# A change to a kernel

A Trainium2 kernel in Tile. Each change is traced through the code before it is run; then its result is given, and at the end why.

## The inputs

From the reference program:

~~~python
D_MODEL = 1024
BATCH = 1
SEQ = 128
DEPTH = 1
DEC_BATCH = 1
DEC_SEQ = 1024
PAST_LEN = 128
GRID_W = 64
D_RNN = 1024
RG_BLOCKS = 16
RG_BW = D_RNN // RG_BLOCKS
CONV_W = 4
RG_C = 8.0
ML_HEADS = 4
ML_DIM = 1024
ML_HD = ML_DIM // ML_HEADS
CHUNK = 64
D_FF = 4 * D_MODEL
ALPHA = (2 * DEPTH) ** 0.25
BETA = (8 * DEPTH) ** -0.25
LN_EPS = 1e-5
IN_SIZES = [D_RNN, D_RNN, ML_DIM, ML_DIM, ML_DIM, ML_DIM, 2 * D_MODEL, 2 * ML_HEADS, 2 * ML_HEADS]
D_IN = sum(IN_SIZES)
kernel_name = "bidir_rglru_mlstm_prefix_diffusion_step"
~~~

The reference program's inputs, by name, type and shape:

~~~text
x_prompt: float32 [1, 128, 1024]
x_sample: float32 [1, 1024, 1024]
state_rglru_h: float32 [1, 1, 2, 1024]
state_mlstm_C: float32 [1, 1, 2, 4, 256, 256]
state_mlstm_n: float32 [1, 1, 2, 4, 256]
state_mlstm_m: float32 [1, 1, 2, 4]
c: float32 [1, 1024]
c_ctx: float32 [1024]
w_ada: float32 [1, 1024, 6144]
b_ada: float32 [1, 6144]
w_in: float32 [1, 1024, 8208]
rg_conv_w: float32 [1, 4, 1024]
rg_conv_b: float32 [1, 1024]
rg_wa: float32 [1, 2, 16, 64, 64]
rg_ba: float32 [1, 2, 1024]
rg_wx: float32 [1, 2, 16, 64, 64]
rg_bx: float32 [1, 2, 1024]
rg_lambda: float32 [1, 2, 1024]
w_rg_proj: float32 [1, 1024, 1024]
ml_b_igate: float32 [1, 2, 4]
ml_b_fgate: float32 [1, 2, 4]
ml_gn_g: float32 [1, 1024]
w_ml_proj: float32 [1, 1024, 1024]
b_merge: float32 [1, 2048]
w_out: float32 [1, 1024, 1024]
ln_g: float32 [1, 2, 1024]
ln_b: float32 [1, 2, 1024]
w_fc: float32 [1, 1024, 4096]
b_fc: float32 [1, 4096]
w_proj: float32 [1, 4096, 1024]
b_proj: float32 [1, 1024]
~~~

## The kernel

This version passes the check below. Parts that the changes do not touch are left out, as marked.

~~~python
import numpy as np
import concourse.bass as bass
import concourse.tile as tile
from concourse import mybir
from contextlib import ExitStack
from concourse.bass_isa import ReduceOp
from concourse.masks import make_identity
F = mybir.dt.float32
R = mybir.dt.float32r
AF = mybir.ActivationFunctionType
OP = mybir.AluOpType
PSUM = bass.MemoryType.PSUM
DRAM = bass.MemoryType.DRAM
D = 1024
KT = 8
T = 1152
NT = 9
C = 384
NC = 3
# ... lines 20 to 23 left out
ALPHA = 2.0 ** 0.25
# ... lines 25 to 33 left out
class Kern:
    GM = [[0, 1, 2], [3, 4, 5], [6, 7, 8], [9, 10, 11], [12, 13, 14, 15]]
    def __init__(self, tc, I, O):
        self.tc, self.nc, self.I, self.O = tc, tc.nc, I, O
        self.sides = []
    def pool(self, st, name, bufs=1, space=None, **k):
        if space is None:
            return st.enter_context(self.tc.tile_pool(name=name, bufs=bufs, reuse_waits="tile", **k))
        if space == PSUM:
            return st.enter_context(self.tc.tile_pool(name=name, bufs=bufs, space=space, reuse_waits="tile", **k))
        return st.enter_context(self.tc.tile_pool(name=name, bufs=bufs, space=space, **k))
# ... lines 45 to 49 left out
            s = self.ring.tile([128, 1024], F, name="ws", tag="ws", bufs=2)
# ... lines 51 to 53 left out
    def split(self, hi, lo, x, eng=None):
        self.nc.scalar.activation(hi, x, AF.Copy)
        (eng or self.nc.vector).tensor_tensor(lo, x, hi.bitcast(F), OP.subtract)
# ... lines 57 to 68 left out
    def w_next(self, key, ahead=2):
# ... lines 70 to 74 left out
    def tick(self, n=1):
        for _ in range(n):
            for g in list(self.sides):
                if next(g, True):
                    self.sides.remove(g)
    def drain(self, g):
        while g in self.sides:
            if next(g, True):
                self.sides.remove(g)
    def pj(self):
        return self.ps.tile([128, 512], F, name="pj", tag="pj", bufs=self.npj)
    def xb(self):
        return self.ps.tile([128, 512], F, name="xb", tag="xb", bufs=self.nxb)
    def mm3(self, out, ah, al, bh, bl, first, last, onto=False):
        mm = self.nc.tensor.matmul
        mm(out, lhsT=ah, rhs=bh, start=first, stop=False, skip_group_check=onto)
        mm(out, lhsT=ah, rhs=bl, start=False, stop=False, skip_group_check=onto)
        mm(out, lhsT=al, rhs=bh, start=False, stop=last, skip_group_check=onto)
    def group(self, w, c):
        ps = self.pj()
# ... lines 95 to 98 left out
    def hilo(self, c):
        if self.X is None:
            self.X = [self.actv.tile([128, KT, T], R, name=n, tag=n) for n in ("hi", "lo")]
# ... lines 102 to 106 left out
    def ln_stats(self, x):
        nc = self.nc
        st = self.small.tile([128, 2, 6], F, name="st", tag="st", bufs=3)
        mv = self.small.tile([128, 4], F, name="mv", tag="mv", bufs=4)
# ... lines 111 to 116 left out
    def normalise(self, out, x, mv):
        self.nc.scalar.activation(out, x, AF.Identity, scale=mv[:, 2:3], bias=mv[:, 3:4])
    def build(self):
        nc, tc, I = self.nc, self.tc, self.I
        win = lambda d: (("in", d), I["w_in"][d])
        seq = []
        for h in range(HEADS):
# ... lines 124 to 127 left out
            seq += [win(48 + i) for i in self.GM[h]]
        seq += [win(0)]
        for d in range(8):
            seq += ([win(d)] if d else []) + [win(8 + d)]
        seq += [win(48 + i) for i in self.GM[4]]
        seq += [(("ml", d), I["w_ml"][d]) for d in range(8)] + [(("rg", d), I["w_rg"][d]) for d in range(8)]
        seq += [(("out", i), I["w_out"][i]) for i in (6, 7)]
        seq += [(("fc", i), I["w_fc"][i]) for i in range(4)]
        self.seq, self.nd, self.ns, self.nu, self.stg, self.blk = seq, 0, 0, 0, {}, {}
        self.lo_pool = False
        with ExitStack() as st:
            st.enter_context(tc.manual_schedule())
            self.dram = self.pool(st, "dram", space=DRAM)
            self.gm_d = [self.dram.tile([128, T], F, name=f"gm{i}") for i in range(16)]
            self.hml_d = [self.dram.tile([128, T], F, name=f"hml{i}") for i in range(8)]
            self.xr_d = self.dram.tile([128, T], F, name="xr_d")
            self.a_d = self.dram.tile([36, T], F, name="a_d")
            self.dc_d = self.dram.tile([36, NT], F, name="dc_d")
# ... lines 146 to 152 stand in the diff
            self.actv = self.pool(st, "actv")
            self.X = None
            self.consts()
            with ExitStack() as s1:
                self.heads(s1)
            with ExitStack() as s1:
                hrp = self.pool(s1, "hr")
                self.HR = [hrp.tile([128, 2, T], F, name=f"hr{i}", tag=f"hr{i}") for i in range(4)]
                with ExitStack() as s2:
                    self.rg(s2)
                with ExitStack() as s2:
                    self.branches(s2, hrp)
            with ExitStack() as s1:
                self.ps = self.pool(s1, "ps4", space=PSUM)
                with ExitStack() as s2:
                    self.ffn1(s2)
                self.ffn2(s1)
# ... lines 170 to 187 left out
    def startup(self, st):
        nc, I = self.nc, self.I
        p = self.pool(st, "start")
        self.ps = ps = self.pool(st, "ps0", space=PSUM)
# ... lines 192 to 209 left out
        acc = [[ps.tile([128, 512], F, name=f"st{i}{c}") for c in range(NC - i)] for i in range(2)]
        tp = ps.tile([128, 16, 2], F, name="tp")
        def ln(t):
            mv = self.ln_stats(xs[t])
# ... lines 214 to 226 left out
        def ada(j):
# ... lines 228 to 235 left out
        def ada_row(j):
            row = p.tile([2, 256], F, name="row", tag="row", bufs=5)
            nc.scalar.activation(row, mods[j], AF.Copy)
            mods[j] = row
        def ada_cols(j):
            row = mods.pop(j)
# ... lines 242 to 283 left out
        self.first = [self.w_next(("in", 24), 1), self.w_next(("in", 25), 0)]
# ... lines 285 to 301 left out
    def gate_rows(self, p):
        nc, O = self.nc, self.O
        row = lambda n: p.tile([128, T], F, name=n, tag=n)
        G = self.G
        LF, Fr, M, A, R1, R2, MR = (row(n) for n in ("LF", "Fr", "M", "A", "R1", "R2", "MR"))
# ... lines 307 to 313 left out
        tiles = lambda x: x.rearrange("p (n t) -> p n t", t=128)
# ... lines 315 to 319 left out
        nc.scalar.activation(A[f], A[f], AF.Exp, scale=-1.0)
        yield
        nc.scalar.activation(A[f], A[f], AF.Ln, bias=self.ones[f, 0:1])
# ... lines 323 to 363 left out
        for i, X in enumerate((R1, R2)):
            for t0 in range(0, NT, 4):
# ... lines 366 to 369 left out
                src = tp[:, :n * 128].rearrange("p (t a b) -> p t a b", a=4, b=32)[:, :, :, 0:4]
                nc.scalar.activation(self.col[:, t0:t0 + n, i].rearrange("p t (a b) -> p t a b", b=4), src, AF.Copy)
                yield
    def rates(self):
# ... lines 374 to 377 left out
        s, s2, q, e = (sm[:, i, :] for i in range(4))
# ... lines 379 to 383 left out
        nc.vector.tensor_tensor(s2, s, s, OP.mult)
        nc.vector.tensor_scalar(q, s2, 1.0 / 19, None, op0=OP.mult)
        for n in (17, 15, 13, 11, 9, 7, 5, 3):
            nc.vector.scalar_tensor_tensor(q, q, 1.0 / n, s2, OP.add, OP.mult)
        nc.vector.scalar_tensor_tensor(q, q, 1.0, s, OP.add, OP.mult)
        nc.vector.tensor_scalar(q, q, 2.0, None, op0=OP.mult)
# ... lines 390 to 401 stand in the diff
                    nc.sync.dma_start(w, I["w_ada2"][k, :, s])
                else:
                    nc.sync.dma_start(w[0:1, :], I["b_ada2"][:, s])
                yield
                if k in (1, 3) and late:
                    late.pop(0)()
                for j in range(2):
                    if k == 0:
                        nc.vector.tensor_scalar(acc[j], w, self.sc[:, k, j:j + 1], None, op0=OP.mult)
                    elif k < KT:
                        nc.vector.scalar_tensor_tensor(acc[j], w, self.sc[:, k, j:j + 1], acc[j], OP.mult, OP.add)
                    else:
                        nc.vector.tensor_tensor(acc[j][0:1, :], acc[j][0:1, :], w[0:1, :], OP.add)
                        nc.gpsimd.partition_all_reduce(acc[j], acc[j], channels=128, reduce_op=ReduceOp.add)
                        late.append(lambda j=j, i=i, a=acc[j]: nc.sync.dma_start(
                            self.mod_d[i // 2][j][:, (i % 2) * 512:(i % 2 + 1) * 512], a[0:1, :]))
        yield
        for f in late:
            yield
            f()
    def heads(self, st):
        nc, I = self.nc, self.I
        self.npj, self.nxb = 2, 6
        pko = self.pko = self.pool(st, "ko")
        ko = lambda name: pko.tile([128, 2, T], F, name=name, tag="ko", bufs=2)
# ... lines 427 to 430 left out
        self.ps = self.pool(st, "ps1", space=PSUM)
# ... lines 432 to 444 left out
        for h in range(HEADS):
# ... lines 446 to 456 left out
            ws = [self.w_next(("v", h, i), 1) for i in range(2 if h else 3)]
# ... lines 458 to 476 left out
            if h == 0:
# ... lines 478 to 494 left out
                ada = self.ada_rest(self.pb, range(6))
# ... lines 496 to 500 left out
            E = [[pb.tile([128, 2, 128], R, name="E", tag=f"E{d}{t}") for t in range(NT)] for d in range(2)]
# ... lines 502 to 573 left out
            if h == HEADS - 1:
                self.drain(ada)
# ... lines 576 to 606 left out
        ps = self.group(w, c)
        s = pool.tile([128, C], F, name="gs", tag="gs", bufs=2)
        nc.scalar.activation(s, ps, AF.Identity, bias=self.pk("bm", g))
        nc.scalar.dma_start(self.gm_d[g][:, c * C:(c + 1) * C], s)
    def recur(self, h, Q, V, Kt, E, Cst, CS, dcy, fill):
        nc, pb, O = self.nc, self.pb, self.O
        self.hst = self.small.tile([128, NT, 6], F, name="hst", tag="hst", bufs=2)
        order = [[0] + list(range(1, NT)), [0] + list(range(NT - 1, 0, -1))]
        steps = [(d, order[d][s]) for s in range(NT) for d in range(2)]
        H = self.H = {}
# ... lines 617 to 632 left out
        for i, (d, t) in enumerate(steps):
# ... lines 634 to 667 left out
            else:
                H[t] = pb.tile([128, 2, 128], F, name="H", tag=f"E{d}{t}").rearrange("p a t -> p (a t)")
# ... lines 670 to 679 left out
    def finalize(self, h):
        nc, pb = self.nc, self.pb
        H, hst, oT = self.H, self.hst, self.oT
        mv = self.small.tile([128, NT, 2], F, name="hmv", tag="hmv")
# ... lines 684 to 705 left out
    def rg(self, st):
        nc, I, O = self.nc, self.I, self.O
        self.npj, self.nxb = 2, 0
        self.ps = self.pool(st, "ps2", space=PSUM)
# ... lines 710 to 719 left out
        def proj(d):
            if d == 0:
                nc.sync.dma_start(XP[:, 2:130], self.xr_d[:, 0:128])
                nc.sync.dma_start(lat(XP)[:, :, 2:66], self.xr_d[:, 128:T].rearrange("p (r w) -> p r w", w=64))
            else:
                w = self.w_next(("in", d))
            for c in range(NC if d else 0):
                ps = self.group(w, c)
                if c == 0:
                    nc.scalar.activation(XP[:, 2:130], ps[:, 0:128], AF.Copy)
                    nc.scalar.activation(lat(XP)[:, 0:4, 2:66], ps[:, 128:384].rearrange("p (r w) -> p r w", w=64), AF.Copy)
                else:
                    r0 = 6 * c - 2
                    nc.scalar.activation(lat(XP)[:, r0:r0 + 6, 2:66], ps.rearrange("p (r w) -> p r w", w=64), AF.Copy)
                self.tick()
            xc = p.tile([128, XW + 1], F, name="xc", tag="xc", bufs=1)
            cw = lambda k: self.pk("conv_w", k * 8 + d)
            nc.vector.tensor_scalar(xc[:, :NF], flat(0, NF), cw(0), self.pk("conv_b", d), OP.mult, OP.add)
            nc.vector.scalar_tensor_tensor(xc[:, :NF], flat(1, NF), cw(1), xc[:, :NF], OP.mult, OP.add)
            nc.vector.scalar_tensor_tensor(xc[:, :NF], flat(2, NF), cw(2), xc[:, :NF], OP.mult, OP.add)
            x = p.tile([128, T], F, name="xd", tag="xd", bufs=2)
            nc.vector.scalar_tensor_tensor(x[:, 0:128], flat(3, 128), cw(3), xc[:, 0:128], OP.mult, OP.add)
            nc.vector.scalar_tensor_tensor(x[:, 128:T].rearrange("p (r w) -> p r w", w=64), lat(XP)[:, :, 3:67], cw(3),
                                           lat(xc)[:, :, 0:64], OP.mult, OP.add)
            XC[d] = x
            w = self.w_next(("in", 8 + d))
            z = self.HR[d // 2][:, d % 2, :]
            for c in range(NC):
                ps = self.group(w, c)
                nc.scalar.activation(z[:, c * C:(c + 1) * C], ps, AF.Copy)
                self.tick()
# ... lines 751 to 753 left out
            s = self.ring.tile([128, 1024], F, name="ws", tag="ws", bufs=2)[:, :512]
# ... lines 755 to 758 left out
        def gates(d, xs, wt):
            ri = []
            for g in range(4):
                ps = self.ps.tile([128, NC, 512], F, name="g3", tag="g3", bufs=2)
                for c in range(NC):
                    ws, cs = slice(g * 128, g * 128 + 128), slice(c * C, (c + 1) * C)
# ... lines 765 to 820 left out
        last = self.GM[4][2:]
        ws = [self.w_next(("in", 48 + g), 2) for g in last]
# ... lines 823 to 834 left out
        while self.sides:
            self.tick()
        self.split2(nh[2], nl[2], nl[2].bitcast(F))
        self.hi, self.lo = nh, nl
        nc.sync.dma_start(O["h"], hl)
    def branches(self, st, hrp):
        nc, I, O = self.nc, self.I, self.O
        self.npj, self.nxb = 3, 5
        self.ps = self.pool(st, "ps3", space=PSUM)
        p2 = self.pool(st, "wo")
        sm = ExitStack()
        p = self.pool(sm, "mrg")
        M = [p.tile([128, KT, C], F, name=f"M{c}", tag=f"M{c}") for c in range(NC)]
        wo = [None] * 8
        def wo_load(i, tile_):
            s = self.ring.tile([128, 1024], F, name="ws", tag="ws", bufs=2)
            nc.sync.dma_start(s, I["w_out"][i])
# ... lines 852 to 857 stand in the diff
            for d in range(8):
                g = p.tile([128, T], F, name="gmr", tag="gmr", bufs=2)
                nc.sync.dma_start(g, self.gm_d[d if br else 8 + d])
                nc.scalar.activation(g, g, AF.Sigmoid)
                if br == 1 and d >= 1:
                    if d <= 4:
                        wo_load(d - 1, hrp.tile([128, 2, 1024], R, name="wo", tag=f"hr{d - 1}"))
                    elif d <= 6:
                        wo_load(d - 1, p2.tile([128, 2, 1024], R, name="wo", tag=f"wo{d}"))
                w = self.w_next(("rg" if br else "ml", d))
                for c in range(NC):
                    ps = self.group(w, c)
                    gc, m = g[:, c * C:(c + 1) * C], M[c][:, d, :]
                    if br == 0:
                        nc.vector.tensor_tensor(m, ps, gc, OP.mult)
                        if d == 7:
                            nh.append(self.hilo(c))
                            for i in range(4):
                                k = slice(2 * i, 2 * i + 2)
                                self.split(nh[c][0][:, k, :], nh[c][1][:, k, :], self.HR[i][:, :, c * C:(c + 1) * C],
                                           nc.gpsimd if i % 2 else None)
                    else:
                        nc.vector.tensor_tensor(gc, ps, gc, OP.mult)
                        nc.vector.tensor_tensor(m, m, gc, OP.add)
                        if d == 7:
                            h, l = self.hilo(c)
                            self.split2(h, l, M[c])
                            mh.append((h, l))
# ... lines 886 to 891 stand in the diff
        p3 = self.pool(st, "wout")
        rows = {}
        def row(n, src):
            t = p3.tile([128, D], F, name=n, tag=n[:2])
            nc.sync.dma_start(t, src.to_broadcast([128, D]))
            rows[n] = t
            return t
        row("g1c", self.mod_d[0][0])
        row("gn", I["ln_g"][0:1, :])
        row("bn", I["ln_b"][0:1, :])
        m2 = self.cp.tile([128, 2, 8, 2], F, name="m2")
        for i in range(2):
            for j in range(2):
                nc.sync.dma_start(m2[:, i, :, j], self.mod_d[1 + i][j].rearrange("o (k p) -> p (o k)", p=128),
# ... lines 906 to 909 left out
        def chain(t, pss):
# ... lines 911 to 919 left out
            mv = self.ln_stats(y)
# ... lines 921 to 925 left out
        def chain2(t):
            y = ys.pop(t)
            nc.sync.dma_start(self.x2_d[t], y)
            mv = self.ln_stats(y)
# ... lines 930 to 932 left out
        def wout(t):
            c, o = t // 3, (t % 3) * 128
            pss = []
# ... lines 936 to 951 left out
        def cols(t, bank=self.pj):
# ... lines 953 to 985 left out
        after = {(0, 0): lambda: self.w_prep(self.nu + 1), (0, 1): lambda: (chain2(7), chain2(8), cols(6, self.xb)()),
                 (1, 0): lambda: cols(7, self.xb)(), (1, 1): lambda: cols(8, self.xb)()}
# ... lines 988 to 991 left out
                after[c, i]()
        self.fcw.append(self.w_next(("fc", 2), 1))
        self.lo_pool = False
        self.relu0.append(self.r0p.tile([128, 1, 2 * C], F, name="r1", tag="r1"))
        for c in range(2):
            ps = self.group(self.fcw[2], c)
# ... lines 998 to 1010 stand in the diff
        self.r0s.close()
        pt = self.pool(st, "tt")
        Th, Tl = [pt.tile([128, 4, 4, 2 * HN], R, name=n) for n in ("Th", "Tl")]
        pe = self.pool(st, "ev")
        B = lambda a, k, s, j: a[:, 4 * k:4 * k + 4, 2 * HN * s + HN * j:2 * HN * s + HN * j + HN]
        def sums(s):
# ... lines 1017 to 1019 left out
            yield
            g, v = nc.gpsimd, nc.vector
            for k in range(4):
                q = lambda a, i: f(a, i)[:, k, :]
                d = {}
                def diff(i, x, y, e):
                    d[i] = pe.tile([128, HN], F, name="e", tag="e", bufs=6)
                    e.tensor_tensor(d[i], x, y, OP.subtract)
                def part(i, e):
                    h, l = (a[:, i, k, HN * s:HN * s + HN] for a in (Th, Tl))
                    nc.scalar.activation(h, d[i], AF.Copy)
                    e.tensor_tensor(l, d[i], h.bitcast(F), OP.subtract)
# ... lines 1032 to 1034 left out
                yield
                diff(3, q(Th, 3), d[1], v)
                part(2, g)
                part(0, v)
                yield
                part(1, g)
                part(3, v)
                yield
        work = (x for s in range(2) for x in sums(s))
# ... lines 1044 to 1049 stand in the diff
                    ps = self.group(w, c)
# ... lines 1051 to 1123 stand in the diff
            bank = {}
            ev = {}
            def mul(n, s, b, first):
                if first:
                    bank[b, s] = self.pj()
                ps = bank[b, s][:, :HN]
                w = ready[base + A[P[n][0]]]
                xh, xl = P[n][1](s)
# ... lines 1132 to 1138 stand in the diff
            hb = lambda i, s, j: H[:, i, 2 * HN * s + HN * j:2 * HN * s + HN * j + HN]
            def out(i, s, j, b, e=None):
                o = hb(i, s, j)
                if e is None:
                    relu(o, bank[b, s][:, :HN], 2 * p + i)
                else:
                    nc.vector.tensor_tensor(o, bank[b, s][:, :HN], ev[e, s], OP.add)
                    relu(o, o, 2 * p + i)
            def end(s):
                q = H[:, :, 2 * HN * s:2 * HN * s + 2 * HN]
                nc.vector.tensor_tensor(q, q, q, OP.mult)
            steps = [(1, 0, "A", True, lambda: keep(1, 0)), (1, 1, "A", True, lambda: keep(1, 1)),
                     (5, 0, "C", True, None), (6, 0, "A", False, lambda: keep(2, 0)),
                     (5, 1, "C", True, None), (6, 1, "A", False, lambda: keep(2, 1)),
                     (7, 0, "A", False, lambda: (keep(3, 0), out(1, 0, 1, "C", 3))),
                     (2, 0, "B", True, lambda: out(0, 0, 0, "B", 1)),
                     (7, 1, "A", False, lambda: (keep(3, 1), out(1, 1, 1, "C", 3))),
                     (4, 0, "A", False, lambda: out(1, 0, 0, "A")),
                     (2, 1, "B", True, lambda: out(0, 1, 0, "B", 1)),
                     (3, 0, "C", False, lambda: (out(0, 0, 1, "C", 2), end(0))),
                     (4, 1, "A", False, lambda: out(1, 1, 0, "A")),
                     (3, 1, "C", False, lambda: (out(0, 1, 1, "C", 2), end(1)))]
            for i, (n, s, b, first, after) in enumerate(steps):
                mul(n, s, b, first)
                if after:
# ... lines 1164 to 1285 stand in the diff
    out = {}
    out["x"] = np.ascontiguousarray(np.concatenate([f("x_prompt")[0], f("x_sample")[0]]).reshape(NT, 128, D))
    colmaj = lambda w: np.ascontiguousarray(w.reshape(KT, 128, w.shape[1] // 128, 128).transpose(2, 1, 0, 3)).reshape(-1, 128, 1024)
    w = f("w_in")[0]
    out["w_in"] = colmaj(w[:, :8192])
    v = w[:, 4096:5120].reshape(2, 4, 128, HEADS, HD).transpose(3, 0, 2, 1, 4)
# ... lines 1292 to 1298 left out
    out["w_out"] = f("w_out")[0].reshape(8, 128, D)
    out["w_fc"] = colmaj(f("w_fc")[0])
    out["w_pr"] = f("w_proj")[0].reshape(32, 128, D)
    ada = f("w_ada")[0].reshape(KT, 128, 6 * D)
    out["w_ada1"] = np.ascontiguousarray(ada[:, :, :2048].reshape(KT, 128, 2, KT, 128).transpose(3, 1, 0, 2, 4)).reshape(KT, 128, KT, 256)
# ... lines 1304 to 1319 left out
    cols = lambda x: x.reshape(-1, 128).T
    rows = lambda z, parts: _rows(z, parts, w.dtype)
# ... lines 1322 to 1339 left out
def kernel(**inputs):
# ... lines 1341 to 1344 left out
    I = {k: nc.dram_tensor(f"in_{k}", v.shape, mybir.dt.from_np(v.dtype), kind="ExternalInput").ap() for k, v in arrays.items()}
    O = {k: nc.dram_tensor(f"out_{k}", s, F, kind="ExternalOutput").ap() for k, s in _OUTS.items()}
# ... lines 1347 to 1353 left out
~~~

## The check

Each version is built for the chip and then run in the instruction-level simulator with its race detector on. The run must end, and the outputs must be finite and agree with the reference within bounds. A version can fail by a data race, a semaphore race, a deadlock, NaN or inf, wrong values, a read of memory that it has not written, or a refusal by the build. The simulator fills memory that was never written with NaN and refuses most reads of bytes that still belong to an earlier tile. Tile gives a tile its slot at its first write; tiles of one tag take their slots in the order in which the code first writes them, while other ready work may be reordered; a deadlock over slots is found when the kernel is built.

## Change 1, to the kernel above

~~~diff
--- before.py
+++ after.py
@@ -146,7 +146,8 @@
             self.mod_d = [[self.dram.tile([1, 1024], F, name=f"mod{i}{j}") for j in range(2)] for i in range(4)]
             self.x2_d = [self.dram.tile([128, D], F, name=f"x2{i}") for i in range(NT)]
             self.u_d = self.dram.tile([128, KT, T], F, name="u_d")
-            self.h_d = [self.dram.tile([128, 2, T], F, name=f"h{i}") for i in range(16)]
+            self.h_d = self.dram.tile([128, 7, 16, 512], F, name="h_d")
+            self.hc_d = self.dram.tile([128, 16, 2, 128], F, name="hc_d")
             self.cp = self.pool(st, "const")
             self.small = self.pool(st, "small")
             self.ring = self.pool(st, "ring")
@@ -390,12 +391,12 @@
         nc.vector.scalar_tensor_tensor(q, lam, 0.0, q, OP.min, OP.subtract)
         nc.vector.tensor_scalar(c8[:, 0, :], q, 8.0, None, op0=OP.mult)
         nc.vector.tensor_scalar(c8[:, 1, :], q, -8.0, None, op0=OP.mult)
-    def ada_rest(self, p, cols):
+    def ada_rest(self, p, cols, bufs=2):
         nc, I = self.nc, self.I
         late = []
         for i in cols:
             s = slice(i * 512, (i + 1) * 512)
-            acc = [p.tile([128, 512], F, name="aacc", tag=f"aacc{j}", bufs=2) for j in range(2)]
+            acc = [p.tile([128, 512], F, name="aacc", tag=f"aacc{j}", bufs=bufs) for j in range(2)]
             for k in range(KT + 1):
                 w = p.tile([128, 512], F, name="aw", tag="aw", bufs=2)
                 if k < KT:
@@ -852,6 +853,7 @@
             self.split(tile_[:, 0], tile_[:, 1], s)
             wo[i] = tile_
         mh, nh = [], []
+        self.sides.append(self.ada_rest(p, range(6, 8), 1))
         for br in range(2):
             if br == 1:
                 self.hi, self.lo = [a for a, _ in nh], [b for _, b in nh]
@@ -886,6 +888,7 @@
                     self.tick()
         wo[6] = self.w_next(("out", 6), 1)
         wo[7] = self.w_next(("out", 7), 0)
+        assert not self.sides
         sm.close()
         self.r0s = ExitStack()
         self.r0p = self.pool(self.r0s, "r0", side="right")
@@ -998,13 +1001,79 @@
             nc.scalar.activation(self.relu0[1][:, 0, c * C:(c + 1) * C], ps, AF.Relu, bias=self.pk("bfc", 2))
     def ffn1(self, st):
         nc, I = self.nc, self.I
-        self.npj = 8
+        self.npj = 6
         ph = self.pool(st, "hid")
         new_h = lambda: ph.tile([128, 2, T], F, name="Hf", tag="Hf", bufs=2)
         def relu(out, x, blk):
             nc.scalar.activation(out, x, AF.Relu, bias=self.pk("bfc", blk))
         def store(p, H):
-            nc.sync.dma_start(self.h_d[p], H)
+            a, b = (H[:, :, 128 + 512 * k:640 + 512 * k] for k in range(2))
+            to = lambda i, n=1: self.h_d[:, i:i + n, p, :]
+            t = lambda: pe.tile([128, 512], F, name="S", tag="S", bufs=5)
+            g = nc.gpsimd
+            s1, s2, s4 = t(), t(), t()
+            g.tensor_tensor(s1, b[:, 0], b[:, 1], OP.add)
+            yield
+            g.tensor_tensor(s2, s1, a[:, 0], OP.subtract)
+            nc.sync.dma_start(self.hc_d[:, p], H[:, :, 0:128])
+            nc.sync.dma_start(to(0, 2), a)
+            yield
+            g.tensor_tensor(b[:, 0], a[:, 0], b[:, 0], OP.subtract)
+            nc.sync.dma_start(to(4)[:, 0], s1)
+            yield
+            g.tensor_tensor(s4, a[:, 1], s2, OP.subtract)
+            nc.sync.dma_start(to(5)[:, 0], s2)
+            yield
+            nc.sync.dma_start(to(2, 2), b)
+            yield
+            nc.sync.dma_start(to(6)[:, 0], s4)
+            yield
+        raw, ready, pos = {}, [], [None, 0]
+        def load(p):
+            if p < 16:
+                raw[p] = []
+                for i in range(2):
+                    r = self.ring.tile([128, 1024], F, name="ws", tag="ws", bufs=2)
+                    nc.sync.dma_start(r, I["w_fc"][2 * p + i])
+                    raw[p].append(r)
+        def put(x, e):
+            if pos[1] % 2 == 0:
+                pos[0] = self.ring.tile([128, 2, 1024], R, name="w", tag="w", bufs=4)
+            o = (pos[1] % 2) * 512
+            w = pos[0][:, :, o:o + 512]
+            pos[1] += 1
+            self.split(w[:, 0], w[:, 1], x, e)
+            ready.append(w)
+        def prep():
+            for p in range(2, 16):
+                r = raw.pop(p)
+                a11, a12, a21, a22 = (r[i][:, 512 * k:512 * k + 512] for i in range(2) for k in range(2))
+                t = lambda: pe.tile([128, 512], F, name="S", tag="S", bufs=5)
+                v, g = nc.vector, nc.gpsimd
+                s1, s2, s4 = t(), t(), t()
+                put(a11, g)
+                v.tensor_tensor(s1, a21, a22, OP.add)
+                yield
+                put(s1, g)
+                v.tensor_tensor(s2, s1, a11, OP.subtract)
+                yield
+                put(s2, g)
+                v.tensor_tensor(a21, a11, a21, OP.subtract)
+                yield
+                put(a21, g)
+                v.tensor_tensor(s4, a12, s2, OP.subtract)
+                yield
+                put(a12, v)
+                yield
+                put(a22, g)
+                load(p + 1)
+                yield
+                put(s4, g)
+                yield
+        weights = prep()
+        def need(n):
+            while len(ready) < n and next(weights, 0) is None:
+                pass
         Hs = [new_h() for _ in range(2)]
         nc.scalar.activation(Hs[0][:, :, 0:2 * C], self.relu0[0], AF.Square)
         nc.scalar.activation(Hs[1][:, 0:1, 0:2 * C], self.relu0[1], AF.Square)
@@ -1044,6 +1113,8 @@
         for p in range(2):
             for i in range(2):
                 w = self.fcw[2 * p + i] if 2 * p + i < 3 else self.w_next(("fc", 3), 0)
+                if p and i:
+                    load(2)
                 for c in range(NC):
                     if c < 2 and 2 * p + i < 3:
                         continue
@@ -1051,73 +1122,24 @@
                     o = Hs[p][:, i, c * C:(c + 1) * C]
                     relu(o, ps, 2 * p + i)
                     nc.scalar.activation(o, o, AF.Square)
-                    for _ in range(5):
+                    for _ in range(6):
                         next(work, None)
-            store(p, Hs[p])
+                    if p and i:
+                        need(c)
         for _ in work:
             pass
-        raw, ready, pos = {}, [], [None, 0]
-        def load(p):
-            if p < 16:
-                raw[p] = []
-                for i in range(2):
-                    r = self.ring.tile([128, 1024], F, name="ws", tag="ws", bufs=2)
-                    nc.sync.dma_start(r, I["w_fc"][2 * p + i])
-                    raw[p].append(r)
-        def put(x, e):
-            if pos[1] % 2 == 0:
-                pos[0] = self.ring.tile([128, 2, 1024], R, name="w", tag="w", bufs=4)
-            o = (pos[1] % 2) * 512
-            w = pos[0][:, :, o:o + 512]
-            pos[1] += 1
-            self.split(w[:, 0], w[:, 1], x, e)
-            ready.append(w)
-        def prep():
-            for p in range(2, 16):
-                r = raw.pop(p)
-                a11, a12, a21, a22 = (r[i][:, 512 * k:512 * k + 512] for i in range(2) for k in range(2))
-                t = lambda: pe.tile([128, 512], F, name="S", tag="S", bufs=3)
-                v, g = nc.vector, nc.gpsimd
-                s1, s2, s4 = t(), t(), t()
-                put(a11, g)
-                v.tensor_tensor(s1, a21, a22, OP.add)
-                yield
-                put(s1, g)
-                v.tensor_tensor(s2, s1, a11, OP.subtract)
-                yield
-                put(s2, g)
-                v.tensor_tensor(a21, a11, a21, OP.subtract)
-                yield
-                put(a21, g)
-                v.tensor_tensor(s4, a12, s2, OP.subtract)
-                yield
-                put(a12, v)
-                yield
-                put(a22, g)
-                load(p + 1)
-                yield
-                put(s4, g)
-                yield
-        load(2)
-        weights = prep()
-        used = [0]
-        def need(n):
-            while len(ready) < n and next(weights, 0) is None:
-                pass
+        stores = [store(p, Hs[p]) for p in range(2)]
         A = {"A11": 0, "S1": 1, "S2": 2, "S3": 3, "A12": 4, "A22": 5, "S4": 6}
         pair = lambda k, j: lambda s: (B(self.X[0], k, s, j), B(self.X[1], k, s, j))
         tt = lambda i: lambda s: tuple(a[:, i, :, HN * s:HN * s + HN] for a in (Th, Tl))
         P = {1: ("A11", pair(0, 0)), 5: ("S1", tt(0)), 6: ("S2", tt(1)), 7: ("S3", tt(2)),
              2: ("A12", pair(1, 0)), 4: ("A22", tt(3)), 3: ("S4", pair(1, 1))}
         need(8)
-        self.ws2 = {}
         def early(i):
             if i == 1:
-                self.load_h(0)
-            if i in (6, 8, 10, 12):
-                self.split_h(0, (i - 6) // 2)
-            if i in (7, 10):
-                self.weight(0, (i - 7) // 3)
+                self.f2_start()
+            if i in (6, 9, 12):
+                self.f2_ahead(i // 3 - 1)
         for p in range(2, 16):
             H = new_h()
             base = 7 * (p - 2)
@@ -1132,7 +1154,6 @@
                 for k in range(4):
                     ks = slice(k * 128, k * 128 + 128)
                     self.mm3(ps, w[:, 0, ks], w[:, 1, ks], xh[:, k, :], xl[:, k, :], first and k == 0, k == 3, not first)
-                used[0] += 1
             def keep(i, s):
                 ev[i, s] = pe.tile([128, HN], F, name="e", tag="e", bufs=6)
                 nc.scalar.activation(ev[i, s], bank["A", s][:, :HN], AF.Copy)
@@ -1164,122 +1185,307 @@
                     after()
                 if i % 2:
                     need(base + 8 + i // 2 + 1)
+                elif stores and next(stores[0], stores) is stores:
+                    stores.pop(0)
                 if p == 15:
                     early(i)
-            store(p, H)
-    def load_h(self, b):
-        for i in range(4):
-            o = 4 * (b % 2) + i
-            self.nc.sync.dma_start(self.X[1][:, o, :].bitcast(F), self.h_d[2 * b + i // 2][:, i % 2, :])
-    def split_h(self, b, i):
-        o = 4 * (b % 2) + i
-        h, l = self.X[0][:, o, :], self.X[1][:, o, :]
-        self.split(h, l, l.bitcast(F))
-    def weight(self, b, i):
-        s = self.ring.tile([128, 1024], F, name="ws", tag="ws", bufs=2)
-        self.nc.sync.dma_start(s, self.I["w_pr"][4 * b + i])
-        if b % 2:
-            w = self.p2.tile([128, 2, 1024], R, name="w", tag="w2", bufs=4)
+            stores.append(store(p, H))
+        for x in stores:
+            for _ in x:
+                pass
+    F2 = [(0, 4), (4, 4), (8, 2), (10, 4), (14, 2)]
+    KINDS = ["B11", "B12", "T1", "T2", "T3", "B21", "T4", "B22"]
+    ROW = {"B11": 0, "T1": 4, "T2": 5, "T3": 2, "B21": 1, "T4": 3, "B22": 6}
+    def f2_unit(self, b, n, i=None):
+        g = self.F2[b][1]
+        if n is None:
+            o, m = 6144 + 1024 * (b % 2), 256
+        elif b == 4:
+            o, m = (8192, 2048, 3072, 4096, 5120, 0, 1024)[n], 512
         else:
-            w = self.ring.tile([128, 2, 1024], R, name="w", tag="w", bufs=4)
-        self.split(w[:, 0], w[:, 1], s, self.nc.gpsimd if b else None)
-        self.ws2[b, i] = w
+            o, m = (7 * b + n) % 3 * 2048, 512
+        return [x.rearrange("p k t -> p (k t)")[:, o:o + g * m].rearrange("p (g t) -> p g t", t=m) for x in self.X]
+    def f2_load(self, b, n):
+        p, g = self.F2[b]
+        l = self.f2_unit(b, n)[1].bitcast(F)
+        if n is None:
+            self.nc.sync.dma_start(l.rearrange("p g (i t) -> p g i t", i=2), self.hc_d[:, p:p + g])
+        else:
+            kind = [k for k in self.KINDS if k != "B12"][n]
+            self.nc.sync.dma_start(l, self.h_d[:, self.ROW[kind], p:p + g, :])
+    def f2_split(self, b, n, i, e=None):
+        g = self.F2[b][1] // 2
+        h, l = (x[:, i * g:i * g + g] for x in self.f2_unit(b, n))
+        self.split(h, l, l.bitcast(F), e)
+    def f2_weight(self, b, kind, x, i, e):
+        o = self.w2.tile([128, 2, 2, 512], R, name="w", tag="w2", bufs=self.nw2) if self.w2 else \
+            self.ring.tile([128, 2, 2, 512], R, name="w", tag="w", bufs=4)
+        for j in range(2):
+            self.split(o[:, j, 0], o[:, j, 1], x[j], e[j])
+        self.wts[b, kind, i] = o
+    def f2_start(self):
+        self.w2, self.wts, self.early = None, {}, []
+        for n in range(2):
+            self.f2_load(0, n)
+        for i in range(2):
+            r = self.ring.tile([128, 2, 512], F, name="ws", tag="ws", bufs=2)
+            for j in range(2):
+                self.nc.sync.dma_start(r[:, j], self.I["w_pr"][2 * (2 * i + j)][:, 0:512])
+            self.early.append(r)
+    def f2_ahead(self, i):
+        if i < 3:
+            if i:
+                r = self.early[i - 1]
+                self.f2_weight(0, "B11", [r[:, 0], r[:, 1]], i - 1, [None, self.nc.gpsimd])
+            if i < 2:
+                self.f2_split(0, 0, i, self.nc.gpsimd if i else None)
     def ffn2(self, st):
         nc, I, O = self.nc, self.I, self.O
+        v, g_ = nc.vector, nc.gpsimd
         self.lo_pool = False
-        p = self.p2 = self.pool(st, "ffn")
-        acc = [p.tile([128, D], F, name=f"acc{t}") for t in range(NT)]
-        bp = p.tile([128, D], F, name="bp", tag="bp")
+        p = self.pool(st, "ffn")
+        Cj = [p.tile([128, 4, 512], F, name=f"C{j}") for j in range(4)]
+        ctx = p.tile([128, D], F, name="ctx")
+        rp = self.pool(st, "raw")
+        big = lambda n, tag: rp.tile([128, D], F, name=n, tag=tag)
+        bp = big("bp", "bp")
+        NB = len(self.F2)
+        raws = {}
+        def load_raw(b):
+            k0, g = self.F2[b]
+            for k in range(g):
+                raws[b, k] = [big("raw", f"r{k}{i}") for i in range(2)]
+                for i in range(2):
+                    nc.sync.dma_start(raws[b, k][i], I["w_pr"][2 * (k0 + k) + i])
+        def source(b, kind, k):
+            f1, f2 = raws[b, k]
+            b11, b12, b21, b22 = f1[:, 0:512], f1[:, 512:D], f2[:, 0:512], f2[:, 512:D]
+            if kind == "T1":
+                v.tensor_tensor(b11, b12, b11, OP.subtract)
+            elif kind == "T2":
+                v.tensor_tensor(b11, b22, b11, OP.subtract)
+            elif kind == "T3":
+                g_.tensor_tensor(b12, b22, b12, OP.subtract)
+            elif kind == "T4":
+                g_.tensor_tensor(b21, b21, b11, OP.subtract)
+            return {"B11": b11, "T1": b11, "T2": b11, "B12": b12, "T3": b12, "B21": b21, "T4": b21, "B22": b22}[kind]
+        pw = self.pool(st, "w2")
+        px = ExitStack()
+        mx = self.pool(px, "mx")
+        Xj = [mx.tile([128, 3, 512], F, name=f"X{j}") for j in range(4)]
+        late = {}
+        H_KINDS = [k for k in self.KINDS if k != "B12"]
+        done, used, tiles = set(), set(), [2, 0]
+        def unit_free(b, n):
+            u = 7 * b + n - 3 if b < NB - 1 else (None, 25, 25, 26, 26, 27, 27)[n]
+            return u is None or u < 0 or u in used
+        def ahead():
+            for b in range(NB):
+                g = self.F2[b][1]
+                load_raw(b)
+                self.f2_load(b, None)
+                split = [lambda i=i: self.f2_split(b, None, i) for i in range(2)]
+                for kind in self.KINDS:
+                    n = H_KINDS.index(kind) if kind != "B12" else None
+                    if n is not None and (b or n):
+                        while not unit_free(b, n):
+                            yield
+                        if b or n > 1:
+                            self.f2_load(b, n)
+                        split += [lambda i=i: self.f2_split(b, n, i, g_ if i or kind in ("T1", "T2") else v) for i in range(2)]
+                    for i in range(g // 2):
+                        if (b, kind, i) not in self.wts:
+                            own = b == NB - 1 and kind in ("B21", "T4", "B22")
+                            while (own and "w" not in late) or (not own and tiles[0] >= tiles[1] + 5):
+                                yield
+                            self.w2, self.nw2 = (late["w"], 3) if own else (pw if tiles[0] % 5 == 4 else None, 1)
+                            tiles[0] += not own
+                            self.f2_weight(b, kind, [source(b, kind, 2 * i + j) for j in range(2)], i, [g_, v])
+                            yield
+                    while split:
+                        split.pop(0)()
+                        yield
+                    done.add((b, kind))
+        work = ahead()
+        def until(b, kind):
+            n = 0
+            while (b, kind) not in done:
+                next(work, None)
+                n += 1
+                assert n < 100
+        def step_work(n=1):
+            for _ in range(n):
+                next(work, None)
+        acc = {"B11": lambda j: Xj[j][:, 0], "T1": lambda j: Cj[j][:, 3], "T2": lambda j: Xj[j][:, 1],
+               "T3": lambda j: Xj[j][:, 2], "B21": lambda j: Cj[j][:, 0], "T4": lambda j: Cj[j][:, 2],
+               "B22": lambda j: Cj[j][:, 1]}
+        half = {"T1": 1, "B21": 0, "T4": 0}
+        def bank(tag="pj", bufs=6):
+            return self.ps.tile([128, 512], F, name="pps", tag=tag, bufs=bufs)
+        def product(b, kind, j, ps, first=True):
+            xh, xl = self.f2_unit(b, H_KINDS.index(kind))
+            g = self.F2[b][1]
+            for k in range(g):
+                w = self.wts[b, kind, k // 2][:, k % 2]
+                s = slice(j * 128, j * 128 + 128)
+                self.mm3(ps, xh[:, k, s], xl[:, k, s], w[:, 0], w[:, 1], first and k == 0, k == g - 1, not first)
+        cx = {}
+        def context(b, kind):
+            i, n = {"B11": (0, 0), "B12": (0, 1), "B21": (1, 0), "B22": (1, 1)}[kind]
+            g = self.F2[b][1]
+            if i == 0:
+                cx[n] = bank("cx", 2)
+            xh, xl = self.f2_unit(b, None)
+            for k in range(g):
+                w = self.wts[b, kind, k // 2][:, k % 2]
+                s = slice(i * 128, i * 128 + 128)
+                self.mm3(cx[n], xh[:, k, s], xl[:, k, s], w[:, 0], w[:, 1], i == 0 and k == 0, i == 1 and k == g - 1)
+            if i == 1 and b < NB - 1:
+                o = slice(512 * n, 512 * n + 512)
+                v.tensor_tensor(ctx[:, o], cx[n], (ctx if b else bp)[:, o], OP.add)
+        rows, x2s = {}, {}
+        def row(n, tag, src):
+            rows[n] = big(n, tag)
+            nc.sync.dma_start(rows[n], src.to_broadcast([128, D]))
+        tile_of = lambda t: ctx if t == 0 else Cj[(t - 1) % 4][:, 2 * ((t - 1) // 4):2 * ((t - 1) // 4) + 2].rearrange("p a n -> p (a n)")
+        def residual(t):
+            y = tile_of(t)
+            x2 = big("x2", ("r21", "r30", "r31")[t % 3])
+            nc.sync.dma_start(x2, self.x2_d[t])
+            g_.tensor_tensor(y, y, rows["g2l" if t else "g2c"], OP.mult)
+            v.scalar_tensor_tensor(y, x2, ALPHA, y, OP.mult, OP.add)
+        def combine(kind):
+            for j in range(4):
+                C, X = Cj[j], Xj[j]
+                add = lambda e, o, x: e.tensor_tensor(o, o, x, OP.add)
+                if kind == "T2":
+                    add(v, X[:, 1], X[:, 0])
+                elif kind == "T3":
+                    add(g_, X[:, 2], X[:, 1])
+                    add(g_, X[:, 1], C[:, 3])
+                    add(v, C[:, 3], X[:, 2])
+                elif kind == "B21":
+                    add(g_, C[:, 0], X[:, 0])
+                elif kind == "T4":
+                    add(g_, C[:, 2], X[:, 2])
+                    residual(5 + j)
+                elif kind == "B22":
+                    add(v, C[:, 1], X[:, 1])
+                    residual(1 + j)
         nc.sync.dma_start(bp, I["b_pr"].to_broadcast([128, D]))
-        rows = {}
-        gate = lambda t: rows["g2l" if t else "g2c"]
-        x2s = {}
-        ws = self.ws2
-        NS = 8
-        def ahead(b):
-            self.load_h(b)
-            yield
-            for i in range(4):
-                self.weight(b, i)
-                yield
-                self.split_h(b, i)
-                yield
-        def proj(b, t):
-            pss = [self.ps.tile([128, 512], F, name="pps", tag="pj", bufs=8) for _ in range(2)]
-            order = [(q, n) for q in range(4) for n in range(2)]
-            if b == NS - 1 and t == NT - 1:
-                order.sort(key=lambda e: e[1])
-            ts = slice(t * 128, (t + 1) * 128)
-            for q, n in order:
-                o = 4 * (b % 2) + q
-                s = slice(n * 512, (n + 1) * 512)
-                w = ws[b, q]
-                self.mm3(pss[n], self.X[0][:, o, ts], self.X[1][:, o, ts], w[:, 0, s], w[:, 1, s], q == 0, q == 3)
-            if b == NS - 1:
-                return pss
-            for n in range(2):
-                s = slice(n * 512, (n + 1) * 512)
-                nc.vector.tensor_tensor(acc[t][:, s], pss[n], (acc[t] if b else bp)[:, s], OP.add)
-        def residual(t):
-            if t < NT:
-                x2s[t] = pt.tile([128, D], F, name="x2", tag="x2", bufs=2)
-                nc.sync.dma_start(x2s[t], self.x2_d[t])
-                nc.gpsimd.tensor_tensor(acc[t], acc[t], gate(t), OP.mult)
-            if t:
-                nc.vector.scalar_tensor_tensor(acc[t - 1], x2s.pop(t - 1), ALPHA, acc[t - 1], OP.mult, OP.add)
-        self.weight(0, 2)
-        self.weight(0, 3)
-        sa = ExitStack()
-        self.sides.append(self.ada_rest(self.pool(sa, "ada"), range(6, 8)))
-        for b in range(NS - 1):
-            nxt = ahead(b + 1)
-            if b == NS - 2:
-                assert not self.sides
-                sa.close()
-                pt = self.pool(st, "tail")
-                for n, src in (("g2c", self.mod_d[3][0]), ("g2l", self.mod_d[3][1]), ("lng", I["ln_g"][1:2, :]),
-                               ("lnb", I["ln_b"][1:2, :])):
-                    rows[n] = pt.tile([128, D], F, name=n)
-                    nc.sync.dma_start(rows[n], src.to_broadcast([128, D]))
-            for t in range(NT):
-                proj(b, t)
-                next(nxt, None)
-                if b == NS - 2:
-                    residual(t)
-                self.tick()
-        def stage_a(t, pss):
-            y = acc[t]
-            st = self.small.tile([128, 2, 6], F, name="st", tag="st", bufs=3)
+        for b in range(NB - 1):
+            for q, kind in enumerate(self.KINDS):
+                until(b, kind)
+                if kind in ("B11", "B12", "B21", "B22"):
+                    context(b, kind)
+                if kind != "B12":
+                    for j in range(4):
+                        ps = bank()
+                        product(b, kind, j, ps)
+                        o = acc[kind](j)
+                        if b:
+                            v.tensor_tensor(o, ps, o, OP.add)
+                        elif kind in half:
+                            h = 512 * half[kind]
+                            v.tensor_tensor(o, ps, bp[:, h:h + 512], OP.add)
+                        else:
+                            nc.scalar.activation(o, ps, AF.Copy)
+                        step_work()
+                    used.add(7 * b + H_KINDS.index(kind))
+                tiles[1] += self.F2[b][1] // 2
+                if b == NB - 2:
+                    if kind == "T3":
+                        row("g2l", "r20", self.mod_d[3][1])
+                        row("g2c", "bp", self.mod_d[3][0])
+                    combine(kind)
+                    if kind == "B22":
+                        residual(0)
+        px.close()
+        late["w"] = self.pool(st, "w3")
+        b = NB - 1
+        until(b, "B22")
+        row("lng", "r00", I["ln_g"][1:2, :])
+        row("lnb", "r01", I["ln_b"][1:2, :])
+        A, Cb, Bb, ev, sts = {}, {}, {}, {}, {}
+        def keep(i, j):
+            if i == 1:
+                x = big("e", ("r21", "r30")[j % 2])
+                ev[1, j], ev[2, j] = x[:, 0:512], x[:, 512:D]
+            elif i == 3:
+                x = big("e", ("r31", "r10")[j % 2])
+                ev[3, j], ev[4, j] = x[:, 0:512], x[:, 512:D]
+            nc.scalar.activation(ev[i, j], A[j], AF.Copy)
+        def finish(t, n, ps, e=None):
+            s = slice(512 * n, 512 * n + 512)
+            y = tile_of(t)
+            if n == 0 or t not in sts:
+                sts[t] = self.small.tile([128, 2, 6], F, name="st", tag="st", bufs=3)
+            if e is not None:
+                v.tensor_tensor(ps, ps, e, OP.add)
+            v.tensor_tensor(ps, ps, rows["g2l" if t else "g2c"][:, s], OP.mult)
+            v.tensor_tensor(y[:, s], y[:, s], ps, OP.add)
+            v.bn_stats(sts[t][:, n, :], y[:, s])
+        def norm(t, last=False):
+            y = tile_of(t)
             mv = self.small.tile([128, 4], F, name="mv", tag="mv", bufs=4)
-            for n in range(2):
-                s = slice(n * 512, (n + 1) * 512)
-                nc.vector.tensor_tensor(pss[n], pss[n], gate(t)[:, s], OP.mult)
-                nc.vector.tensor_tensor(y[:, s], y[:, s], pss[n], OP.add)
-                nc.vector.bn_stats(st[:, n, :], y[:, s])
-            nc.vector.bn_aggr(mv[:, 0:2], st)
+            v.bn_aggr(mv[:, 0:2], sts[t])
             self.rstd(mv[:, 2:3], mv[:, 1:2])
-            if t < NT - 1:
-                nc.vector.scalar_tensor_tensor(mv[:, 3:4], mv[:, 0:1], -1.0, mv[:, 2:3], OP.mult, OP.mult)
-                self.normalise(y, y, mv)
-                nc.gpsimd.tensor_tensor(y, y, rows["lng"], OP.mult)
+            if last:
+                for s in (slice(0, 512), slice(512, D)):
+                    v.scalar_tensor_tensor(y[:, s], y[:, s], mv[:, 0:1], rows["lng"][:, s], OP.subtract, OP.mult)
+                    v.scalar_tensor_tensor(y[:, s], y[:, s], mv[:, 2:3], rows["lnb"][:, s], OP.mult, OP.add)
+                    nc.scalar.dma_start(O["y"][t][:, s], y[:, s])
                 return
-            for s in (slice(0, 512), slice(512, D)):
-                nc.vector.scalar_tensor_tensor(y[:, s], y[:, s], mv[:, 0:1], rows["lng"][:, s], OP.subtract, OP.mult)
-                nc.vector.scalar_tensor_tensor(y[:, s], y[:, s], mv[:, 2:3], rows["lnb"][:, s], OP.mult, OP.add)
-                nc.scalar.dma_start(O["y"][t][:, s], y[:, s])
-        def stage_c(t):
-            y = acc[t]
-            nc.gpsimd.tensor_tensor(y, y, rows["lnb"], OP.add)
+            v.scalar_tensor_tensor(mv[:, 3:4], mv[:, 0:1], -1.0, mv[:, 2:3], OP.mult, OP.mult)
+            self.normalise(y, y, mv)
+            g_.tensor_tensor(y, y, rows["lng"], OP.mult)
+            g_.tensor_tensor(y, y, rows["lnb"], OP.add)
             nc.sync.dma_start(O["y"][t], y)
-        for t in range(NT):
-            pss = proj(NS - 1, t)
-            if t == 0:
-                residual(NT)
-            if t == NT - 1:
-                stage_c(t - 1)
-            stage_a(t, pss)
-            if 0 < t < NT - 1:
-                stage_c(t - 1)
+        def do(P, j):
+            if P == 1:
+                A[j] = bank()
+                product(b, "B11", j, A[j])
+                keep(1, j)
+            elif P == 5:
+                Cb[j] = bank()
+                product(b, "T1", j, Cb[j])
+            elif P == 6:
+                product(b, "T2", j, A[j], False)
+                keep(2, j)
+            elif P == 7:
+                product(b, "T3", j, A[j], False)
+                keep(3, j)
+                t = ev[4, j]
+                v.tensor_tensor(t, Cb[j], ev[3, j], OP.add)
+                v.tensor_tensor(t, t, rows["g2l"][:, 512:D], OP.mult)
+                y = tile_of(5 + j)[:, 512:D]
+                v.tensor_tensor(y, y, t, OP.add)
+            elif P == 2:
+                Bb[j] = bank()
+                product(b, "B21", j, Bb[j])
+                finish(1 + j, 0, Bb[j], ev[1, j])
+            elif P == 4:
+                product(b, "T4", j, A[j], False)
+                finish(5 + j, 0, A[j])
+                v.bn_stats(sts[5 + j][:, 1, :], tile_of(5 + j)[:, 512:D])
+                norm(5 + j)
+            elif P == 3:
+                product(b, "B22", j, Cb[j], False)
+                finish(1 + j, 1, Cb[j], ev[2, j])
+                norm(1 + j)
+        seq = [(1, 0), (5, 0), (6, 0)]
+        for j in range(4):
+            n = j + 1
+            seq += [(1, n), (7, j), (5, n), (2, j), (4, j), (3, j), (6, n)] if n < 4 else \
+                   ["B11", (7, j), "B12", (2, j), (4, j), (3, j), "B21", "B22"]
+        for x in seq:
+            if isinstance(x, str):
+                context(b, x)
+                if x[1] == "2":
+                    finish(0, int(x[2]) - 1, cx[int(x[2]) - 1])
+            else:
+                do(*x)
+        norm(0, True)
 _OUTS = {"y": (NT, 128, D), "h": (128, 8, 2), "C": (2, HEADS, HD, HD), "n": (2, HEADS, HD), "m": (2, HEADS)}
 def _layout(a):
     f = lambda n: np.asarray(a[n])
~~~

### Trace

1. Hunks in order.
 - `h_d` becomes one DRAM tile [128,7,16,512], with a new `hc_d`.
 - `ada_rest` gains `bufs`.
 - `branches` appends `ada_rest(p, range(6, 8), 1)` to the sides and asserts that they are empty before `sm.close()`.
 - `ffn1` gets `npj = 6`, a generator `store`, the moved `load`/`put`/`prep`/`need`, S tiles with 5 buffers, and `early` calling `f2_start` and `f2_ahead`.
 - `load_h`, `split_h` and `weight` are replaced by the `f2_*` methods, which hold units of `X[0]`/`X[1]`.
 - `ffn2` is rewritten: `Cj`, `Xj`, `ctx`, raw rows, `ahead()`, PSUM tags `pj` (6) and `cx` (2).

2. Sides. `range(6, 8)` gives 2 columns of 9 steps plus the tail with the late DMAs, about 22 advances. `branches` runs 2 x 8 x 3 = 48 trips of its innermost loop, and `self.tick()` stands at the end of that region. 48 exceeds 22, and the tick is per trip, so the assert holds. With `bufs=1`, column 7's `aacc` first write waits for the all-reduce and the late DMA of column 6. Those DMAs are popped at `k in (1, 3)`, while the column 7 write comes at k = 0. Does this lock? `late` is shared across columns, so the pops at k = 1 and k = 3 of column 7 issue the column 6 DMAs on the sync queue. The sync instructions before the first pop are the `aw` loads of k = 0 and k = 1. With `aw` at two buffers, both can land without waiting on column 7's vector writes. The k = 3 pop comes after the loads of k = 2 and k = 3. The k = 2 load reuses the k = 0 `aw` slot, which is read by `tensor_scalar(acc[j], ...)` for j = 0 and j = 1, and j = 1 wants the old `aacc1`, whose DMA is popped only at k = 3. That would be a ring if the sync queue kept strict program order. Other ready work may be reordered, and the late DMA for j = 1 is ready once its all-reduce is done, so a scheduler that lets it ahead of the k = 2 load breaks the ring. How far the builder does this under `manual_schedule()` is not printed. It stays a risk, not a finding.

3. PSUM in `ffn1`. One trip of p makes banks A0, A1, C0, C1, B0, B1, six in all. The next trip's A0 comes in the code after the last read of all six: A0's final read is `out(1, 0, 0, "A")` at step 9, and C1's is at step 13. Six `pj` plus two `cx` make 8 banks, which fits the 8 that the Trainium skill gives for PSUM.

4. `store` against `Hf` with 2 buffers. At p = 2, `H` is first written at i = 6 by `out(1, 0, 1, "C", 3)`, in the slot of `Hs[0]`. `store(0)` advances at even i: s1 at 0; s2 and two DMAs at 2; the `b[:, 0]` update at 4; s4 at 6; the DMA of `b` at 8. So two reads of `Hs[0]` come later in the code than the write that needs its slot. Does anything of theirs stand behind the stalled `relu` on ScalarE? s4 is on GpSimd, and the puts before it (i = 5) have their ScalarE halves ahead of the `relu`. The DMA of `b` is on sync; the next `load` comes with the sixth put. `need(8)` leaves one put of p = 3 done, i = 1, 3, 5, 7 give puts 2 to 5, and i = 9 gives put 6 and `load(4)`. That is after i = 8, so the two reads finish and the slot opens.

5. S tiles. First writes per trip run st1, p2, st2, p4, st4, p1'. With five slots st4 can take the slot of p1, whose last read is at i = 1; st2' and p4' can take those of p4, read at i = 11, and of st4, whose DMA is at i = 10. Five are enough.

6. Ring tags at p = 15. By i = 1 `prep` (98 entries) is exhausted, so all readers of raw 15 are issued before `f2_start` takes both `ws` slots. Tiles 45 to 48 hold entries 90 to 97. The two weight tiles of `f2_ahead` replace 45 and 46, used by step 5. No lock here.

7. `f2_start` writes units (0,0) and (0,1) into `X[1]`, flat 0 to 2047 and 2048 to 4095, which is inside rows k = 0 to 3. Those rows are read only by `pair(0, 0)` at steps 0 and 1, already issued at i = 1. The `h_d` rows of p = 0 to 3 were stored many trips before.

8. Who splits unit (0,0)? The load puts raw fp32 h into the low half only: `l = self.f2_unit(b, n)[1].bitcast(F)`. The high half comes from `f2_split(0, 0, i)` for i = 0 (slabs 0, 1) and i = 1 (slabs 2, 3). The call is `if i in (6, 9, 12): self.f2_ahead(i // 3 - 1)`. By hand: 6 // 3 - 1 = 1; 9 // 3 - 1 = 2; 12 // 3 - 1 = 3. In `f2_ahead(1)`, weight 0 is made and `f2_split(0, 0, 1, gpsimd)` runs. In `f2_ahead(2)`, weight 1 is made and there is no split. `f2_ahead(3)` fails `if i < 3` and does nothing. The value 0 is never passed.

9. Does `ahead()` close the gap? Its guard is `if n is not None and (b or n):`; for b = 0 and "B11", n = 0 and the branch is skipped, so no split is added. Both B11 weights exist in `self.wts`, so `done` gets (0, "B11") and `product(0, "B11", j, ps)` runs. For k = 0 and 1 its `xh[:, k, s]` reads `X[0]` flat 0 to 1023, still the FFN input's high part, and `xl` is the whole raw h. The product becomes (stale high + h) times w for these slabs.

10. What kind of failure? `X[0]` is one long-lived tile, fully written in `branches`, so no unwritten or foreign bytes are read, and its values are finite. Tile orders the DMA write before the matmul, so no race arises. The wrong `Xj[j][:, 0]` goes through `combine` into `X[:, 1]` and `C[:, 0]`, thence into most latent outputs. A float32r matmul on data that a plain DMA wrote might draw a builder check; the Trainium skill does not say.

11. Remaining places. `unit_free` follows the mod 3 slots: unit 7b + n waits for the one three earlier. For the last block, n = 0 sits at 8192, the context area of even b is 6144 to 7167 and odd b 7168 to 8191, so these are disjoint. `tile_of(5 + j)` is `C[:, 2:4]` and `tile_of(1 + j)` is `C[:, 0:2]`, matching T4/T1 and B21/B22.

12. Weighing: the missing `f2_split(0, 0, 0)` is certain on every schedule and adds a stale activation term to B11 of the first block. The slot question of step 2 is only possible. The forecast is finite but wrong `y`.

Verdict before the run: it gives wrong values (chance of passing: 4 in 100).

### Result

The version deadlocked.

~~~text
DeadlockException: Deadlock detected!
Tile aw_11495 (needed by I-11496, InstDMACopy from kernel.py::403) is waiting for a slot of tag 'aw' (without tag= or offset=, a tile's tag is its name) of pool 'mrg' (bufs=2); all of that tag's slots are held by aw_11434, aw_11464.
Tile aacc_11433 (needed by I-11463, InstTensorScalarPtr from kernel.py::411) is waiting for a slot of tag 'aacc1' of pool 'mrg' (bufs=1); all of that tag's slots are held by aacc_11135.
Tile pj_11566 (needed by I-11567, InstMatmult from kernel.py::90) is waiting for a slot of tag 'pj' (without tag= or offset=, a tile's tag is its name) of pool 'ps3' (bufs=3); all of that tag's slots are held by pj_11466, pj_11505, pj_11535.
If the tiles on a line above must be live at the same time, raise bufs= for their tag or give some of them another tag.
  line 1553, in kernel: with tile.TileContext(nc) as tc:
~~~

## Trying a fix

Step 2's ring: `aacc_11433` waits for `aacc_11135`, whose DMA sits at k = 3 behind `aw_11495`, while `aw_11434` and `aw_11464` stay unread; `pj_11566` queues behind. Both pops must precede column 7's first writes. Step 8's missing split needs `f2_ahead(0)`, so its index is mended too.

~~~diff
--- before.py
+++ after.py
@@ -405,5 +405,5 @@
                     nc.sync.dma_start(w[0:1, :], I["b_ada2"][:, s])
                 yield
-                if k in (1, 3) and late:
+                while k == 0 and late:
                     late.pop(0)()
                 for j in range(2):
@@ -1140,5 +1140,5 @@
                 self.f2_start()
             if i in (6, 9, 12):
-                self.f2_ahead(i // 3 - 1)
+                self.f2_ahead(i // 3 - 2)
         for p in range(2, 16):
             H = new_h()
~~~

At k = 0 both saved DMAs are now issued before either accumulator is written, so every release stands earlier in the code than the write that needs it, even with one buffer. The advance count is unchanged, and no space is added. Indices 0, 1, 2 make both splits and both weights. The remaining risk is a later deadlock or a space limit in the rewritten `ffn2`, which the first fault may have hidden; a pass is more likely than not. Chance of passing: 72 in 100.

The patched version passed the check.

The run confirms that the two edits together pass; the patched version was not run on a chip, and the index edit was not tested alone. The patch cures the ring. It gives up the spacing of the stores, also in `ada_rest(self.pb, range(6))`, where two buffers did not need it. Two words go too far: `aw_11434` is not "unread", as its j = 0 read could run, and "Both pops must precede" column 7's first writes is too strict: each pop only has to stand ahead of the k = 2 load. The pop for j = 0, at k = 1, already did, and only the pop for j = 1, at k = 3, did not.

## Why change 1 failed

The rule comes from code and message: the last reader of a slot was issued behind a load that needs the slot's next writer. Before the change, `bufs=2` gave column 7 a fresh slot per tag, so its first writes did not wait for the late DMAs of column 6. The second fault, traced but not run alone, has its own rule: a unit loaded raw into the low half must be split before a product reads it.

On a chip. The build stops while the instructions are being ordered, so no program exists and nothing reaches a chip.

The trace in hindsight. Step 2 traced the ring correctly, then rated it only a risk: "Other ready work may be reordered, and the late DMA for j = 1 is ready once its all-reduce is done". It left open whether the DMA could overtake the k = 2 load on sync. The printed `st.enter_context(tc.manual_schedule())` hinted against that by its name, and the message shows the blocked load was not overtaken. Comparing `bufs=1` with the old `bufs=2` would also have shown the lost protection.

Step 12 compounded it by ranking a value fault first. A slot deadlock is found while building, before any value exists.

Steps 8 and 9 hold by arithmetic, though no run showed their wrong values: `i // 3 - 1` gives 1, 2, 3, so `f2_ahead(0)` never happens. The patched version has `i // 3 - 2`, which gives 0, 1, 2. Step 10 needed no builder doubt to support its verdict.

Step 4 names the wrong stalled instruction. At i = 6 `out(1, 0, 1, "C", 3)` has `e = 3`, so the first write of `H` is the `nc.vector.tensor_tensor` ahead of the `relu`, and it is VectorE that waits for the slot. The step's result stands, since the two later reads of `Hs[0]` are on GpSimd and on the sync queue, and neither waits for vector work issued after that write.

To carry over. When a change cuts the buffers of a tag while a generator defers a tile's last read, check that the deferred read is issued before the first write of the tile that takes its slot, or at least before any load on its queue that needs a slot which that writer must free.
